# A change to a kernel

A Trainium2 kernel in raw Bass. Each change is traced through the code before it is run; then its result is given, and at the end why.

## The inputs

From the reference program:

~~~python
D_MODEL = 1024
BATCH = 1
SEQ = 256
DEPTH = 2
N_A_LAYERS = DEPTH // 2
N_B_LAYERS = DEPTH - N_A_LAYERS
N_DENSE = (DEPTH + 1) // 2
N_MOE = DEPTH // 2
NORM_EPS = 1e-6
MLSTM_HEADS = 4
MLSTM_DQK = D_MODEL // (2 * MLSTM_HEADS)
MLSTM_DV = D_MODEL // MLSTM_HEADS
MLSTM_CHUNK = 64
MLSTM_PROJ = MLSTM_HEADS * (2 * MLSTM_DQK + 2 * MLSTM_DV + 2)
MLSTM_SPLITS = (MLSTM_HEADS * MLSTM_DQK,
                2 * MLSTM_HEADS * MLSTM_DQK,
                2 * MLSTM_HEADS * MLSTM_DQK + MLSTM_HEADS * MLSTM_DV,
                2 * MLSTM_HEADS * MLSTM_DQK + 2 * MLSTM_HEADS * MLSTM_DV,
                2 * MLSTM_HEADS * MLSTM_DQK + 2 * MLSTM_HEADS * MLSTM_DV + MLSTM_HEADS)
ATT_HEADS = 8
ATT_KV_HEADS = 2
HEAD_DIM = D_MODEL // ATT_HEADS
MOBA_BLOCK = 256
MOBA_TOPK = 3
QUERY_BLOCK = 128
ROPE_THETA = 500000.0
ROT_DIM = HEAD_DIM // 4
D_FF = 2816
N_EXPERTS = 8
TOP_K_EXPERTS = 2
D_EXPERT = 3584
kernel_name = 'yoco_mlstm_moba_moe_block'
def setup_inputs(seed: int = 0) -> dict:
    key = jax.random.key(seed)
    ks = jax.random.split(key, 20)
    f32 = jnp.float32
    def w(k, shape, fan_in):
        return jax.random.normal(k, shape, f32) * (fan_in ** -0.5)
    def g(k, shape):
        return 1.0 + 0.02 * jax.random.normal(k, shape, f32)
    x = jax.random.normal(ks[0], (BATCH, SEQ, D_MODEL), f32)
    b_i = 0.1 * jax.random.normal(ks[3], (N_A_LAYERS, MLSTM_HEADS), f32)
    b_f = jnp.linspace(3.0, 6.0, MLSTM_HEADS, dtype=f32)[None, :] + 0.1 * jax.random.normal(ks[4], (N_A_LAYERS, MLSTM_HEADS), f32)
    return {
        'x': x,
        'mlstm_norm': g(ks[1], (N_A_LAYERS, D_MODEL)),
        'mlstm_w_in': w(ks[2], (N_A_LAYERS, D_MODEL, MLSTM_PROJ), D_MODEL),
        'mlstm_b_if': jnp.stack([b_i, b_f], axis=1),
        'mlstm_out_norm': g(ks[5], (N_A_LAYERS, MLSTM_HEADS * MLSTM_DV)),
        'mlstm_w_out': w(ks[6], (N_A_LAYERS, MLSTM_HEADS * MLSTM_DV, D_MODEL), MLSTM_HEADS * MLSTM_DV),
        'ffn_norm': g(ks[7], (DEPTH, D_MODEL)),
        'dense_w_gu': w(ks[8], (N_DENSE, D_MODEL, 2 * D_FF), D_MODEL),
        'dense_w_down': w(ks[9], (N_DENSE, D_FF, D_MODEL), D_FF),
        'moe_router': w(ks[10], (N_MOE, D_MODEL, N_EXPERTS), D_MODEL),
        'moe_w_gu': w(ks[11], (N_MOE, N_EXPERTS, D_MODEL, 2 * D_EXPERT), D_MODEL),
        'moe_w_down': w(ks[12], (N_MOE, N_EXPERTS, D_EXPERT, D_MODEL), D_EXPERT),
        'kv_norm': g(ks[13], (D_MODEL,)),
        'kv_w': w(ks[14], (D_MODEL, 2 * ATT_KV_HEADS * HEAD_DIM), D_MODEL),
        'moba_norm': g(ks[15], (N_B_LAYERS, D_MODEL)),
        'moba_w_q': w(ks[16], (N_B_LAYERS, D_MODEL, ATT_HEADS * HEAD_DIM), D_MODEL),
        'moba_w_o': w(ks[17], (N_B_LAYERS, ATT_HEADS * HEAD_DIM, D_MODEL), ATT_HEADS * HEAD_DIM),
        'final_norm': g(ks[18], (D_MODEL,)),
    }
def setup_inputs(seed=0):
    import zlib
    import numpy as np
    out = dict(_drawn_inputs(seed))
    spreads = {}
    factors = {'kv_norm': 3.171, 'moba_norm': 3.458, 'final_norm': 2.904}
    for name, (base, spread) in spreads.items():
        noise = np.random.default_rng([zlib.crc32(name.encode()), seed]).standard_normal(out[name].shape)
        drawn = base * np.exp(spread * noise) if base else spread * noise
        out[name] = __import__('jax').numpy.asarray(drawn.astype(out[name].dtype))
    for name, factor in factors.items():
        out[name] = (out[name] * factor).astype(out[name].dtype)
    return out
~~~

## The kernel

This version passes the check below. Parts that the changes do not touch are left out, as marked.

~~~python
from contextlib import ExitStack
import concourse.bass as bass
from concourse import mybir
ALU = mybir.AluOpType
ACT = mybir.ActivationFunctionType
F32 = mybir.dt.float32
F32R = mybir.dt.float32r
I32 = mybir.dt.int32
AX = mybir.AxisListType.X
P = 128
EPS = 1e-6
FAR = 1e30
D = 1024
S = 256
TT = S // P
KT = D // P
MH, MK, MV = 4, 128, 256
# ... lines 18 to 51 left out
PV_BANK = [(0, 7), (1, 2), (3, 4), (5, 6)]
# ... lines 53 to 57 left out
def yoco_block(nc, x_in, mlstm_norm, w_in, b_if, out_norm, w_out, ffn_norm, w_gu, w_down, router,
               e_gu, e_down, kv_norm, kv_w, moba_norm, w_q, w_o, final_norm, rope, out):
    with ExitStack() as ctx:
        def sem(name):
            return ctx.enter_context(nc.semaphore(name))
        def keep(name, shape, dt=F32):
            return ctx.enter_context(nc.sbuf_tensor(name, shape, dt))
        raw = keep("raw", [P, RAW, UNIT])
        wh = keep("wh", [P, SPL, UNIT], F32R)
        wl = keep("wl", [P, SPL, UNIT], F32R)
        x = keep("x", [P, TT, D])
        xr = keep("xr", [P, TT, D])
        xh = keep("xh", [P, KT, S], F32R)
        xl = keep("xl", [P, KT, S], F32R)
        ident = keep("ident", [P, P])
        ones = keep("ones", [P, P])
        onerow = keep("onerow", [MH, S])
        zero = keep("zero", [P, 512], F32R)
        before = keep("before", [P, P])
        late_st = keep("late_st", [P, S])
        late_ts = keep("late_ts", [P, S])
        iota_s = keep("iota_s", [P, SLOTS])
        iota_e = keep("iota_e", [P, TT, NE])
        iota_e8 = keep("iota_e8", [P, TT, NE])
        sel = keep("sel", [MH, MH, P])
        grows = keep("grows", [48, P])
        gains = keep("gains", [P, 48])
        cs = keep("cs", [P, TT, 2, HALF])
        bif = keep("bif", [MH, 2])
        ss = keep("ss", [P, TT])
# ... lines 88 to 93 stand in the diff
        gmoe = keep("gmoe", [P, D])
        phase = ExitStack()
        def sb(name, shape, dt=F32):
            return phase.enter_context(nc.sbuf_tensor(name, shape, dt))
        graw = sb("graw", [P, KT, 2 * MH])
        gh = sb("gh", [P, KT, 2 * MH], F32R)
        gl = sb("gl", [P, KT, 2 * MH], F32R)
        qT = sb("qT", [P, MH, S])
        kT = sb("kT", [P, MH, S])
        v = sb("v", [P, TT, MH, MV + 1])
        sigo = sb("sigo", [P, TT, D])
        gsb = sb("gsb", [P, TT, 2 * MH])
        rows = sb("rows", [MH, 9, S])
        cols = sb("cols", [P, 4, MH])
        enm = sb("enm", [P, TT, MH])
        E = sb("E", [P, MH, 384])
        den = sb("den", [P, TT, MH])
        rden = sb("rden", [P, TT, MH])
# ... lines 112 to 117 stand in the diff
        f_h = sb("f_h", [P, TT, FC])
        f_hth = sb("f_hth", [P, 2, S], F32R)
        f_htl = sb("f_htl", [P, 2, S], F32R)
        phase.close()
        yh2 = sb("yh2", [P, KT, S], F32R)
        yl2 = sb("yl2", [P, KT, S], F32R)
        kvs = sb("kvs", [P, TT, 2 * KVH * HD])
        aqT = sb("aqT", [P, AH, S])
        akT = sb("akT", [P, KVH, S])
        tmp = sb("tmp", [P, 4, TT, AH, HALF])
# ... lines 128 to 135 left out
        xrh = sb("xrh", [P, TT, D], F32R)
        xrl = sb("xrl", [P, TT, D], F32R)
# ... lines 138 to 146 left out
        ywh = sb("ywh", [SLOTS, D], F32R)
        ywl = sb("ywl", [SLOTS, D], F32R)
# ... lines 149 to 171 left out
        ps = [ctx.enter_context(nc.psum_tensor(f"ps{b}", [P, 512], F32)) for b in range(8)]
# ... lines 173 to 176 left out
        x_here = sem("x_here")
        gn_here = sem("gn_here")
# ... lines 179 to 183 left out
        gains_ready = sem("gains_ready")
        nrm_a = sem("nrm_a")
        nrm_d = sem("nrm_d")
        xr0 = sem("xr0")
# ... lines 188 to 196 left out
        v_one = sem("v_one")
# ... lines 198 to 206 left out
        r_done = sem("r_done")
        z_t = sem("z_t")
        z_cols = sem("z_cols")
        e_nm = sem("e_nm")
        m_bc = sem("m_bc")
        d_done = sem("d_done")
        e_done = sem("e_done")
        s_mm = sem("s_mm")
        p_done = sem("p_done")
        pv_done = sem("pv_done")
# ... lines 217 to 222 stand in the diff
        f_mul = sem("f_mul")
        f_t = sem("f_t")
        f_hi = sem("f_hi")
        f_lo = sem("f_lo")
        kv_out = sem("kv_out")
        aq_out = sem("aq_out")
        k_rope = sem("k_rope")
        q_rope = sem("q_rope")
        k_t = sem("k_t")
        q_t = sem("q_t")
# ... lines 233 to 287 left out
        block = ctx.enter_context(nc.Block())
        @block.sync
        def _(sp):
            def load(n, i, dst, src, after=None):
                if after is not None:
                    sp.wait_ge(lo_split, after)
                sp.dma_start(dst, src).then_inc(raw_full[i % RAW], 16)
            def free(n):
                return n - RAW + 1 if n >= RAW else None
            def load_kn(n, w, col, half, step=None):
                src = rows512(w)[:, 4 * half:4 * half + 4, col:col + 512]
# ... lines 299 to 304 stand in the diff
                    load_kn(U_IN + 2 * j + half, w_in[0], 512 * j, half)
            for j in range(2):
                for half in range(2):
                    load_kn(U_OUT + 2 * j + half, w_out[0], 512 * j, half)
            def ffn_gu(i, after, col):
                sp.wait_ge(lo_split, after)
                sp.dma_start(kc(raw, i % RAW), rows512(w_gu[0])[:, :, bass.ds(col, FC)]
                             ).then_inc(raw_full[i % RAW], 16)
            def ffn_down(i, after, row):
                src = w_down[0][bass.ds(row, FC), :].rearrange("(k p) n -> p k n", p=P)
                sp.wait_ge(lo_split, after)
                sp.dma_start(fn(raw, i % RAW), src).then_inc(raw_full[i % RAW], 16)
            ffn_gu(U_FFN, U_FFN - RAW + 1, 0)
            ffn_gu(U_FFN + 1, U_FFN + 1 - RAW + 1, FF)
            with sp.Fori(0, (NFC - 1) // 2) as it:
# ... lines 320 to 333 left out
            def load_expert(e, q, first, last):
                gu = e_gu[0].rearrange("e (k p) n -> e p k n", p=P)
                dn = e_down[0].rearrange("e (k p) n -> e p k n", p=P)
                for i in range(first, last):
# ... lines 338 to 345 left out
                    sp.wait_ge(lo_split, q * UE + (n - RAW + 1))
                    sp.dma_start(dst, src).then_inc(raw_full[n % RAW], 16)
            with sp.Fori(0, NE) as e:
                load_expert(e, e, 0, UE)
            load_expert(0, NE, 0, 2)
            sp.wait_ge(flag_set, 1)
            over = sp.value_load(flag[0:1, 0:1], min_val=0, max_val=S)
            with sp.If(over > SLOTS):
                load_expert(0, NE, 2, UE)
                with sp.Fori(1, NE) as e:
                    load_expert(e, e + NE, 0, UE)
                load_expert(0, 2 * NE, 0, 2)
            for t in range(TT):
                sp.wait_ge(fin, t + 1)
                sp.dma_start(out_v[:, t, :], xr[:, t, :]).then_inc(stored, 16)
            sp.wait_ge(stored, 16 * TT)
# ... lines 362 to 384 left out
            pool.iota(iota_e8[:], pattern=[[0, TT], [1, NE]], base=NE, channel_multiplier=0,
                      allow_small_or_imprecise_dtypes=True).then_inc(pool_ready, 1)
        @block.scalar
        def _(act):
            def split(i, c=0):
                act.wait_ge(raw_full[i % RAW], 16 * c + 16 * (i // RAW + 1))
                if i >= SPL:
                    act.wait_ge(unit_done, RAW * c + (i - SPL + 1))
                act.activation(wh[:, i % SPL, :], raw[:, i % RAW, :], ACT.Copy).then_inc(hi_split, 1)
            def norm_square(i, tile0):
# ... lines 395 to 401 stand in the diff
                act.activation(dst[:, c, :], ps[TURN_BANKS[k][c // 2]][:, c % 2 * S:c % 2 * S + S], ACT.Copy,
                               scale=gains[:, 8 * gain + c:8 * gain + c + 1]).then_inc(x_hi, 1)
            def turn(k, gain, pairs):
                for m in pairs:
# ... lines 406 to 430 stand in the diff
            act.dma_start(gfin[:], final_norm.partition_broadcast(P)).then_inc(c_late, 16)
            act.wait_ge(unit_done, 2)
            for h in range(MH):
                act.activation(qT[:, h, :], ps[h][:, 0:S], ACT.Copy).then_inc(q_out, 1)
            split(4)
            split(5)
            split(6)
            split(7)
            act.wait_ge(unit_done, 6)
            act.activation(v[:, 0, 0:2, 0:MV], ps[1][:].rearrange("p (h n) -> p h n", h=2), ACT.Copy).then_inc(va_out, 1)
            act.wait_ge(r_abs, 1)
            act.activation(rows[:, 3, :], rows[:, 2, :], ACT.Exp, scale=-1.0).then_inc(r_ln, 1)
# ... lines 443 to 447 left out
            act.activation(v[:, 0, 2:4, 0:MV], ps[3][:].rearrange("p (h n) -> p h n", h=2), ACT.Copy).then_inc(va_out, 1)
            split(10)
            act.wait_ge(z_cols, 1)
            act.activation(enm[:], cols[:, 2:4, :], ACT.Exp, scale=-1.0).then_inc(e_nm, 1)
            split(11)
            act.wait_ge(unit_done, 10)
            for t in range(TT):
                act.activation(sigo[:, t, 0:512], ps[5 + t][:], ACT.Sigmoid).then_inc(o_out, 1)
            split(12)
            for h in range(MH):
                act.wait_ge(d_done, h + 1)
                act.activation(E[:, h, :], E[:, h, :], ACT.Exp, scale=-1.0).then_inc(e_done, 1)
            split(13)
            act.wait_ge(unit_done, 12)
# ... lines 462 to 476 stand in the diff
            split(16)
            turn(2, 2, (0, 1))
            split(17)
            turn(2, 2, (2, 3))
            norm_square(1, (resid, 3))
            norm_root(1)
            split(18)
            def silu_chunk(c, i):
                act.wait_ge(unit_done, RAW * c + (i + 1))
                for t in range(TT):
                    last = act.activation(f_sg[:, t, :], ps[GATE_BANK][:, FC * t:FC * t + FC], ACT.Silu,
                                          scale=rs[:, t:t + 1])
                last.then_inc(f_silu, 1)
# ... lines 490 to 496 stand in the diff
                for jj in range(2):
                    a = U_FFN + 2 + 3 * jj
                    split(a + 2, it)
                    ffn_hi(2 * it + (jj + 1))
                    split(a + 3, it)
                    act.wait_ge(f_mul, 2 * it + (jj + 1))
                    silu_chunk(it, a)
                    split(a + 4, it)
            ffn_hi(NFC)
            split(U_KV + 1)
            turn(3, 3, range(4))
            norm_square(2, (resid, 7))
            norm_root(2)
            split(U_KV + 2)
            for c in range(KT):
# ... lines 512 to 518 stand in the diff
            split(U_KV + 4)
            split(U_KV + 5)
            act.wait_ge(unit_done, U_Q + 2)
            act.activation(xr[:, 0, 0:512], ps[6][:], ACT.Copy, scale=rs[:, 0:1]).then_inc(aq_out, 1)
            split(U_KV + 6)
            act.wait_ge(k_t, 1)
            act.activation(akT[:], ps[4][:].rearrange("p (h s) -> p h s", h=KVH), ACT.Copy).then_inc(kt_out, 1)
            split(U_KV + 7)
            act.wait_ge(unit_done, U_Q + 4)
            act.activation(xr[:, 0, 512:1024], ps[0][:], ACT.Copy, scale=rs[:, 0:1]).then_inc(aq_out, 1)
            split(U_KV + 8)
            for b in (0, 2):
                act.wait_ge(q_t, b + 1)
                act.activation(aqT[:, 2 * b:2 * b + 2, :], ps[b][:].rearrange("p (h s) -> p h s", h=2), ACT.Copy
                               ).then_inc(qt_out, 1)
            for g in range(6):
                act.wait_ge(a_nb, g + 1)
                for h, t, ap in att_heads(g):
                    act.activation(ap, ap, ACT.Exp, bias=nb[:, t, h:h + 1], scale=HD ** -0.5,
                                   accum_out=sm[:, t, h:h + 1])\
                       .then_inc(a_exp, 1)
            for h in range(0, AH, 2):
                act.wait_ge(a_pt, h + 1)
                act.activation(pT[:, h, :], ps[ATT_BANK[h]][:, 0:384], ACT.Copy).then_inc(a_pto, 1)
            for h in range(AH):
                act.wait_ge(a_o, h + 1)
                act.activation(xh[:, h, :], ps[ATT_BANK[h]][:, 0:S], ACT.Copy).then_inc(a_hi, 1)
            split(U_O + 3)
            split(U_O + 4)
            def turn_f32(m):
                act.wait_ge(x_turned, 16 + m + 1)
                for c in (2 * m, 2 * m + 1):
                    act.activation(hnT[:, c, :], ps[TURN_BANKS[4][m]][:, c % 2 * S:c % 2 * S + S], ACT.Copy,
                                   scale=gains[:, 40 + c:40 + c + 1]).then_inc(r_tout, 1)
            turn_f32(0)
            split(U_O + 5)
            norm_square(3, (resid, 11))
            turn_f32(2)
            norm_root(3)
            for t in range(TT):
                act.wait_ge(hn_ready, t + 1)
                act.activation(xrh[:, t, :], xr[:, t, :], ACT.Copy).then_inc(hn_hi, 1)
            act.wait_ge(top_m, 1)
            act.activation(ee[:], dd[:], ACT.Exp).then_inc(top_e, 1)
            def expert_hi(q):
                for b in range(2):
                    act.wait_ge(moe_xg, 2 * q + (b + 1))
                    act.activation(xeh[:, 4 * b:4 * b + 4, :], ps[3 + b][:].rearrange("p (k s) -> p k s", k=4),
                                   ACT.Copy).then_inc(moe_xh, 1)
            expert_hi(0)
            def expert(q):
                c = (UE // RAW) * q
                def hidden_hi(j):
                    act.wait_ge(moe_t, NEC * q + (j + 1))
                    act.activation(hth[:], ps[2][:].rearrange("p (k s) -> p k s", k=4), ACT.Copy).then_inc(moe_hth, 1)
                for i in range(UE):
# ... lines 575 to 582 left out
                    if (kind, j, half) == ("u", 2, 1):
                        act.wait_ge(moe_pt, q + 1)
                        act.activation(phT[:], ps[7][:, 0:S], ACT.Copy).then_inc(moe_ptr, 1)
# ... lines 586 to 588 left out
                    split(U_MOE + i + 2, c)
                act.wait_ge(unit_done, UE * q + (U_MOE + UE))
                act.wait_ge(moe_w, q + 1)
                for b in range(2):
                    act.activation(ywh[:, 512 * b:512 * b + 512], ps[5 + b][:], ACT.Copy, scale=wcol[:, 0:1]
                                   ).then_inc(moe_yh, 1)
            with act.Fori(0, NE) as e:
                expert(e)
            act.wait_ge(flag_set, 1)
            over = act.value_load(flag[0:1, 0:1], min_val=0, max_val=S)
# ... lines 599 to 605 stand in the diff
            links = [0]
            def link(ins):
                links[0] += 1
                ins.then_inc(chain, 1)
                dve.wait_ge(chain, links[0])
            def split(i, c=0):
                dve.wait_ge(hi_split, RAW * c + (i + 1))
                dve.tensor_tensor(wl[:, i % SPL, :], raw[:, i % RAW, :], f32(wh[:, i % SPL, :]), ALU.subtract
                                  ).then_inc(lo_split, 1)
            def norm_sum(i, tile1=None):
                if tile1 is not None:
                    dve.wait_ge(*tile1)
# ... lines 618 to 626 stand in the diff
                                         in1=f32(hi[:, c, :]), op0=ALU.mult, op1=ALU.subtract).then_inc(x_lo, 1)
            def turn(k, gain, pairs):
                for m in pairs:
                    dve.wait_ge(x_hi, 8 * k + 2 * m + 2)
                    turn_lo(k, 2 * m, xh, xl, gain)
                    turn_lo(k, 2 * m + 1, xh, xl, gain)
            def add(t, n, bank):
                dve.tensor_tensor(x[:, t, 512 * n:512 * n + 512], x[:, t, 512 * n:512 * n + 512], ps[bank][:],
                                  ALU.add).then_inc(resid, 1)
            dve.memset(eps[:], EPS).then_inc(v_one, 1)
            dve.memset(f32(zero[:]), 0.0).then_inc(v_one, 1)
            dve.memset(v[:, :, :, MV:MV + 1], 1.0).then_inc(v_one, 1)
            norm_sum(0, (x_here, 16 * TT))
            norm_rs(0)
            dve.tensor_scalar(xr[:, 1, :], x[:, 1, :], rs[:, 1:2], None, ALU.mult).then_inc(xr1, 1)
# ... lines 642 to 649 stand in the diff
            dve.wait_ge(g_hi, 1)
            dve.tensor_tensor(gl[:], graw[:], f32(gh[:]), ALU.subtract).then_inc(g_lo, 1)
            split(4)
            dve.wait_ge(unit_done, 4)
            for h in range(MH):
                dve.tensor_copy(kT[:, h, :], ps[4 + h][:, 0:S]).then_inc(k_out, 1)
            split(5)
            dve.wait_ge(g_mm, 1)
            dve.tensor_copy(gsb[:], ps[0][:, 0:16].rearrange("p (t g) -> p t g", t=TT)).then_inc(g_sb, 1)
            split(6)
            dve.wait_ge(unit_done, 6)
            dve.tensor_copy(v[:, 1, 0:2, 0:MV], ps[2][:].rearrange("p (h n) -> p h n", h=2)).then_inc(vd_out, 1)
            dve.wait_ge(g_rows, 1)
            dve.tensor_scalar(rows[:, 0, :], ps[0][0:MH, 0:S], bif[:, 0:1], None, ALU.add).then_inc(r_done, 1)
            link(dve.tensor_scalar(rows[:, 1, :], ps[0][0:MH, S:2 * S], bif[:, 1:2], None, ALU.add))
            dve.scalar_tensor_tensor(out=rows[:, 2, :], in0=rows[:, 1, :], scalar=-1.0, in1=rows[:, 1, :],
                                     op0=ALU.mult, op1=ALU.max).then_inc(r_abs, 1)
            split(7)
            dve.wait_ge(r_ln, 2)
            link(dve.scalar_tensor_tensor(out=rows[:, 5, :], in0=rows[:, 1, :], scalar=0.0, in1=rows[:, 4, :],
                                          op0=ALU.min, op1=ALU.subtract))
            dve.wait_ge(pool_ready, POOL_ALL)
            link(dve.tensor_tensor_scan(rows[:, 6, :], onerow[:], rows[:, 5, :], 0.0, ALU.mult, ALU.add))
            dve.wait_ge(r_done, 1)
            link(dve.tensor_tensor(rows[:, 7, :], rows[:, 0, :], rows[:, 6, :], ALU.subtract))
            link(dve.tensor_tensor_scan(rows[:, 8, :], rows[:, 7, :], rows[:, 7, :], 0.0, ALU.max, ALU.max))
            dve.tensor_tensor(rows[:, 0, :], rows[:, 6, :], rows[:, 8, :], ALU.add).then_inc(r_done, 1)
            split(8)
            dve.wait_ge(unit_done, 8)
            dve.tensor_copy(v[:, 1, 2:4, 0:MV], ps[4][:].rearrange("p (h n) -> p h n", h=2)).then_inc(vd_out, 1)
# ... lines 680 to 690 left out
                dve.scalar_tensor_tensor(out=E[:, h, S:S + P], in0=mb[:, P:S], scalar=cols[:, 1, h:h + 1],
                                         in1=late_st[:, 0:P], op0=ALU.subtract, op1=ALU.max).then_inc(d_done, 1)
            split(12)
            split(13)
            for h in range(MH):
                dve.wait_ge(s_mm, h + 1)
                dve.wait_ge(e_done, h + 1)
                dve.scalar_tensor_tensor(out=E[:, h, :], in0=ps[3 + h][:, 0:384], scalar=MK ** -0.5, in1=E[:, h, :],
                                         op0=ALU.mult, op1=ALU.mult).then_inc(p_done, 1)
            dve.wait_ge(e_nm, 1)
# ... lines 701 to 719 stand in the diff
            dve.wait_ge(unit_done, 14)
            for t in range(TT):
                add(t, 0, 4 + t)
            split(16)
            turn(2, 2, (0, 1))
            split(17)
            dve.wait_ge(unit_done, 16)
            for t in range(TT):
                add(t, 1, 6 + t)
            norm_sum(1, (resid, 4))
            turn(2, 2, (2, 3))
# ... lines 731 to 733 left out
            def ffn_mul(j, up):
                dve.wait_ge(f_silu, j)
                dve.wait_ge(unit_done, up)
                for t in range(TT):
                    last = dve.scalar_tensor_tensor(out=f_h[:, t, :], in0=ps[UP_BANK][:, FC * t:FC * t + FC],
                                                    scalar=rs[:, t:t + 1], in1=f_sg[:, t, :], op0=ALU.mult,
                                                    op1=ALU.mult)
# ... lines 741 to 757 left out
            for t in range(TT):
                add(t, 0, Y_BANK[t][0])
            dve.wait_ge(unit_done, U_KV)
            for t in range(TT):
                add(t, 1, Y_BANK[t][1])
            norm_sum(2, (resid, 8))
            turn(3, 3, range(4))
# ... lines 765 to 771 left out
            def rope_rotate(full, n_heads):
                a, b = full[:, :, :, 0:HALF], full[:, :, :, HALF:ROT]
                for g in range(TT):
# ... lines 775 to 777 left out
                    dve.tensor_tensor(w[0], a[:, g], cos, ALU.mult)
                    dve.tensor_tensor(w[1], b[:, g], sin, ALU.mult)
                    dve.tensor_tensor(w[2], b[:, g], cos, ALU.mult)
                    link(dve.tensor_tensor(w[3], a[:, g], sin, ALU.mult))
                    dve.tensor_tensor(a[:, g], w[0], w[1], ALU.subtract)
                    last = dve.tensor_tensor(b[:, g], w[2], w[3], ALU.add)
                    if g == 0:
                        link(last)
# ... lines 786 to 790 left out
            dve.tensor_scalar(xr[:, 1, 0:512], ps[7][:], rs[:, 1:2], None, ALU.mult).then_inc(aq_out, 1)
# ... lines 792 to 794 left out
            dve.tensor_scalar(xr[:, 1, 512:1024], ps[1][:], rs[:, 1:2], None, ALU.mult).then_inc(aq_out, 1)
            dve.wait_ge(aq_out, 4)
            rope_rotate(xr[:].rearrange("p t (h d) -> p t h d", h=AH), AH).then_inc(q_rope, 1)
# ... lines 798 to 802 left out
            for g in range(6):
# ... lines 804 to 807 left out
                link(dve.tensor_tensor(scg, ps[ATT_SBANK[g]][:].rearrange("p (h s) -> p h s", h=heads), mask, ALU.add))
                link(dve.tensor_reduce(mx[:, t, h0:h0 + heads], scg, AX, ALU.max))
                dve.tensor_scalar(nb[:, t, h0:h0 + heads], mx[:, t, h0:h0 + heads], -HD ** -0.5, None, ALU.mult
                                  ).then_inc(a_nb, 1)
            count = 0
            for g in range(6):
# ... lines 814 to 816 left out
                link(dve.reciprocal(rsm[:, t, h0:h0 + heads], sm[:, t, h0:h0 + heads]))
                scg = sc[:, g, :].rearrange("p (h s) -> p h s", h=heads)
                dve.tensor_tensor(scg, scg, rsm[:, t, h0:h0 + heads].unsqueeze(2).to_broadcast([P, heads, n]), ALU.mult
# ... lines 820 to 828 left out
            for t in range(TT):
                add(t, 0, 2 + t)
            split(U_O + 4)
            def turn_f32(m):
                dve.wait_ge(x_turned, 16 + m + 1)
                for c in (2 * m, 2 * m + 1):
                    dve.tensor_scalar(hnT[:, c, :], ps[TURN_BANKS[4][m]][:, c % 2 * S:c % 2 * S + S],
                                      gains[:, 40 + c:40 + c + 1], None, ALU.mult).then_inc(r_tout, 1)
# ... lines 837 to 839 left out
            for t in range(TT):
                add(t, 1, 4 + t)
# ... lines 842 to 845 left out
            for t in range(TT):
                dve.scalar_tensor_tensor(out=xr[:, t, :], in0=x[:, t, :], scalar=rs[:, t:t + 1], in1=gmoe[:],
                                         op0=ALU.mult, op1=ALU.mult).then_inc(hn_ready, 1)
            dve.wait_ge(r_mm, 1)
            for t in range(TT):
                last = dve.tensor_scalar(lg[:, t, :], ps[2][:, NE * t:NE * t + NE], rs[:, t:t + 1], None, ALU.mult)
            link(last)
            def wide(col):
                return col[:].unsqueeze(2).to_broadcast([P, TT, NE])
            def first_max(src, m, i, oh):
                link(dve.tensor_reduce(m[:], src[:], AX, ALU.max))
                link(dve.tensor_tensor(eq[:], src[:], wide(m), ALU.is_equal))
                link(dve.scalar_tensor_tensor(out=cand[:], in0=eq[:], scalar=-float(NE), in1=iota_e8[:],
                                              op0=ALU.mult, op1=ALU.add))
                link(dve.tensor_reduce(i[:], cand[:], AX, ALU.min))
                link(dve.tensor_tensor(oh[:], iota_e[:], wide(i), ALU.is_equal))
            first_max(lg, m1, i1, oh1)
            link(dve.scalar_tensor_tensor(out=l2[:], in0=oh1[:], scalar=-3e38, in1=lg[:], op0=ALU.mult, op1=ALU.add))
            first_max(l2, m2, i2, oh2)
            dve.tensor_tensor(msk[:], oh1[:], oh2[:], ALU.add).then_inc(top_d, 1)
            dve.tensor_tensor(dd[:], m2[:], m1[:], ALU.subtract).then_inc(top_m, 1)
            dve.wait_ge(hn_hi, TT)
            dve.tensor_tensor(xrl[:], xr[:], f32(xrh[:]), ALU.subtract).then_inc(hn_lo, 1)
            dve.wait_ge(rk_mm, 1)
            dve.wait_ge(top_d, 1)
            link(dve.scalar_tensor_tensor(out=eq[:], in0=ps[5][:, 0:2 * NE].rearrange("p (t e) -> p t e", t=TT),
                                          scalar=1.0, in1=msk[:], op0=ALU.add, op1=ALU.mult))
            link(dve.tensor_scalar(rank[:, 0:NE, :], eq[:].rearrange("p t e -> p e t"), -1.0, None, ALU.add))
            dve.tensor_scalar(rank[:, NE, :], rank[:, 0, :], -float(SLOTS), None, ALU.add)
            link(dve.tensor_reduce(most[:], ps[5][:, 2 * NE:3 * NE], AX, ALU.max))
# ... lines 876 to 887 left out
            link(dve.tensor_scalar(w2[:], ee[:], 1.0, None, ALU.add))
            link(dve.reciprocal(w1[:], w2[:]))
            link(dve.tensor_tensor(w2[:], ee[:], w1[:], ALU.mult))
            dve.tensor_tensor(cmb[:], oh1[:], wide(w1), ALU.mult)
            link(dve.tensor_tensor(cmb2[:], oh2[:], wide(w2), ALU.mult))
            link(dve.tensor_tensor(cmb[:], cmb[:], cmb2[:], ALU.add))
            cmb_et = cmb[:].rearrange("p t e -> p e t")
            link(dve.tensor_copy(cw[:, :, :, 0], cmb_et))
# ... lines 896 to 902 left out
            def expert(q, e):
# ... lines 904 to 908 left out
                for i in range(UE):
# ... lines 910 to 912 left out
                    if (kind, half) == ("u", 1):
                        dve.wait_ge(unit_done, UE * q + (U_MOE + i))
                        dve.wait_ge(moe_silu, NEC * q + (j + 1))
                        dve.tensor_tensor(hh[:], sg[:], ps[1][:], ALU.mult).then_inc(moe_h, 1)
                    if (kind, j, half) == ("d", 1, 1):
                        dve.wait_ge(moe_ptr, q + 1)
                        dve.tensor_reduce(wcol[:], ps[7][:, S:S + 2], AX, ALU.add).then_inc(moe_w, 1)
# ... lines 920 to 926 left out
                for b in range(2):
                    dve.wait_ge(moe_yh, 2 * q + (b + 1))
                    dve.scalar_tensor_tensor(out=ywl[:, 512 * b:512 * b + 512], in0=ps[5 + b][:],
                                             scalar=wcol[:, 0:1], in1=f32(ywh[:, 512 * b:512 * b + 512]),
                                             op0=ALU.mult, op1=ALU.subtract).then_inc(moe_yl, 1)
                dve.wait_ge(moe_bank, 4 * q + 4)
                for k in range(4):
                    t, n = k // 2, k % 2
                    dve.wait_ge(moe_sc, 4 * q + (k + 1))
                    xs = x[:, t, 512 * n:512 * n + 512]
                    dve.tensor_tensor(xs, xs, ps[SC_BANK[k]][:], ALU.add).then_inc(moe_bank, 1)
# ... lines 938 to 942 left out
            with dve.If(over > SLOTS):
                dve.tensor_scalar(rank[:], rank[:], -float(SLOTS), None, ALU.add).then_inc(flag_set, 1)
# ... lines 945 to 950 left out
            for t in range(TT):
                dve.scalar_tensor_tensor(out=xr[:, t, :], in0=x[:, t, :], scalar=rs[:, t:t + 1], in1=gfin[:],
                                         op0=ALU.mult, op1=ALU.mult).then_inc(fin, 1)
        @block.tensor
        def _(pe):
# ... lines 956 to 968 left out
            def turn(k, m, src):
                bank = ps[TURN_BANKS[k][m]]
                for c in (2 * m, 2 * m + 1):
                    for t in range(TT):
                        last = pe.transpose(bank[:, c % 2 * S + t * P:c % 2 * S + (t + 1) * P],
                                            src[:, t, c * P:(c + 1) * P], ident[:])
                last.then_inc(x_turned, 1)
            pe.wait_ge(pool_ready, POOL_ALL)
            pe.wait_ge(gn_here, 16 * 6)
            pe.transpose(ps[0][:, 0:48], grows[:], ident[0:48, 0:48]).then_inc(gains_t, 1)
            pe.wait_ge(xr0, 1)
            pe.wait_ge(xr1, 1)
            for m in range(4):
                turn(0, m, xr)
            pe.wait_ge(gains_ready, 1)
# ... lines 984 to 1013 left out
            for a, (row, t) in enumerate([(7, 0), (7, 1), (0, 0), (0, 1)]):
# ... lines 1015 to 1034 left out
                pe.matmul(ps[3 + h][:, S:S + P], kT[:, h, P:S], qT[:, h, P:S], start=True, stop=True
                          ).then_inc(s_mm, 1)
            pe.wait_ge(v_one, 3)
            for h in range(MH):
                pe.wait_ge(p_done, MH if h >= 2 else h + 1)
                if h == 0:
                    pe.wait_ge(d_done, MH)
                if h == 1:
                    pe.wait_ge(o_out, 4)
                pe.matmul(ps[PV_BANK[h][0]][:, 0:MV + 1], E[:, h, 0:P], v[:, 0, h, :], start=True, stop=True
                          ).then_inc(pv_done, 1)
# ... lines 1046 to 1056 stand in the diff
                        turn(2, 0, x)
                        turn(2, 1, x)
                    project(U_OUT + 2 * n + half, half, (4 + 2 * n, 5 + 2 * n), xh, xl)
            pe.wait_ge(resid, 4)
            turn(2, 2, x)
            turn(2, 3, x)
            def gate_up(i, bank, c=0, turned=None):
                pe.wait_ge(lo_split, RAW * c + (i + 1))
                for t in range(TT):
                    for f in range(KT):
                        if turned is not None and t == 0:
# ... lines 1068 to 1108 left out
            turn(3, 0, x)
            turn(3, 1, x)
            pe.wait_ge(resid, 8)
            turn(3, 2, x)
            turn(3, 3, x)
# ... lines 1114 to 1128 left out
            for h in range(AH):
                for t in range(TT):
                    last = pe.transpose(ps[h // 2][:, (h % 2) * S + t * P:(h % 2) * S + (t + 1) * P],
                                        xr[:, t, h * HD:(h + 1) * HD], ident[:])
# ... lines 1133 to 1157 left out
            for n in range(2):
                for half in range(2):
                    pe.wait_ge(a_lo, 4 * half + 4 if n == 0 else AH)
                    if (n, half) == (1, 1):
                        pe.wait_ge(resid, 10)
                        turn(4, 0, x)
                        turn(4, 1, x)
                    project(U_O + 2 * n + half, half, (2 + 2 * n, 3 + 2 * n), xh, xl)
            pe.wait_ge(resid, 12)
            turn(4, 2, x)
            turn(4, 3, x)
# ... lines 1169 to 1182 left out
            def gather():
                for b in range(2):
                    for kk in range(4):
                        f = 4 * b + kk
                        for t in range(TT):
                            for k, src in enumerate((xrh, xrl)):
# ... lines 1189 to 1254 left out
_INS = ['x', 'mlstm_norm', 'mlstm_w_in', 'mlstm_b_if', 'mlstm_out_norm', 'mlstm_w_out', 'ffn_norm', 'dense_w_gu',
        'dense_w_down', 'moe_router', 'moe_w_gu', 'moe_w_down', 'kv_norm', 'kv_w', 'moba_norm', 'moba_w_q',
# ... lines 1257 to 1262 left out
def kernel(**inputs):
# ... lines 1264 to 1273 left out
    args.append(nc.dram_tensor("out_0_dram", (1, S, D), F32, kind="ExternalOutput").ap())
# ... lines 1275 to 1277 left out
~~~

## The check

Each version is built for the chip and then run in the instruction-level simulator with its race detector on. The run must end, and the outputs must be finite and agree with the reference within bounds. A version can fail by a data race, a semaphore race, a deadlock, NaN or inf, wrong values, a read of memory that it has not written, or a refusal by the build. The simulator fills memory that was never written with NaN and refuses most reads of bytes that still belong to an earlier tile.

## Change 1, to the kernel above

~~~diff
--- before.py
+++ after.py
@@ -88,6 +88,9 @@
         eps = keep("eps", [P, 1])
         warm = keep("warm", [P, 1])
         rms = keep("rms", [P, TT])
+        var = keep("var", [P, TT])
+        r0 = keep("r0", [P, TT])
+        t1 = keep("t1", [P, TT])
         rs = keep("rs", [P, TT])
         rt = keep("rt", [P, KT, NE])
         gfin = keep("gfin", [P, D])
@@ -112,6 +115,10 @@
         hss = sb("hss", [P, TT, MH])
         hrms = sb("hrms", [P, TT, MH])
         hrs = sb("hrs", [P, TT, MH])
+        hvar = sb("hvar", [P, TT, MH])
+        hr0 = sb("hr0", [P, TT, MH])
+        ht1 = sb("ht1", [P, TT, MH])
+        nqs = sb("nqs", [P, TT, MH])
         junk = sb("junk", [P, TT, MH, MV])
         phase.close()
         f_sg = sb("f_sg", [P, TT, FC])
@@ -217,6 +224,7 @@
         rd_done = sem("rd_done")
         h_raw = sem("h_raw")
         h_rms = sem("h_rms")
+        h_rs = sem("h_rs")
         h_norm = sem("h_norm")
         y_half = sem("y_half")
         f_silu = sem("f_silu")
@@ -299,6 +307,8 @@
                 load(n, n, kn(raw, n % RAW), src, free(n))
             for t in range(TT):
                 sp.dma_start(x[:, t, :], x_v[:, t, :]).then_inc(x_here, 16)
+            for k, g in enumerate([mlstm_norm[0], out_norm[0], ffn_norm[0]]):
+                sp.dma_start(grows[8 * k:8 * k + 8, :], g.rearrange("(k p) -> k p", p=P)).then_inc(gn_here, 16)
             sp.wait_ge(gn_here, 16 * 6)
             for j in range(6):
                 for half in range(2):
@@ -395,7 +405,7 @@
                 act.wait_ge(*tile0)
                 act.activation(xr[:, 0, :], x[:, 0, :], ACT.Square, accum_out=ss[:, 0:1]).then_inc(nrm_a, 1)
             def norm_root(i):
-                act.wait_ge(nrm_d, 2 * i + 1)
+                act.wait_ge(nrm_d, 6 * i + 1)
                 act.wait_ge(nrm_a, 2 * i + 1)
                 act.activation(rms[:], ss[:], ACT.Sqrt, scale=1.0 / D, bias=eps[:, 0:1]).then_inc(nrm_a, 1)
             def turn_hi(k, c, dst, gain):
@@ -406,25 +416,27 @@
                     act.wait_ge(x_turned, 4 * k + m + 1)
                     turn_hi(k, 2 * m, xh, gain)
                     turn_hi(k, 2 * m + 1, xh, gain)
-            for k, g in enumerate([mlstm_norm[0], out_norm[0], ffn_norm[0], kv_norm, moba_norm[0],
-                                   ffn_norm[1]]):
+            def gain_rows(k, g):
                 act.dma_start(grows[8 * k:8 * k + 8, :], g.rearrange("(k p) -> k p", p=P)).then_inc(gn_here, 16)
+            act.wait_ge(v_one, 1)
+            act.activation(warm[:], eps[:], ACT.Sqrt)
+            gain_rows(3, kv_norm)
+            gain_rows(4, moba_norm[0])
+            gain_rows(5, ffn_norm[1])
+            norm_square(0, (x_here, 16 * TT))
+            norm_root(0)
+            act.wait_ge(nrm_d, 6)
+            act.activation(xr[:, 0, :], x[:, 0, :], ACT.Copy, scale=rs[:, 0:1]).then_inc(xr0, 1)
+            split(0)
+            act.wait_ge(gains_ready, 1)
+            turn(0, 0, range(4))
             act.dma_start(graw[:], rows512(w_in[0])[:, :, 3072:3080]).then_inc(c_here, 16)
             act.dma_start(bif[:], b_if[0].rearrange("b h -> h b"), allow_slow_non_contiguous=True).then_inc(c_here, 16)
             act.dma_start(cs[:], rope.rearrange("(t p) c h -> p t c h", p=P)).then_inc(c_here, 16)
-            act.wait_ge(v_one, 1)
-            act.activation(warm[:], eps[:], ACT.Sqrt)
-            norm_square(0, (x_here, 16 * TT))
-            norm_root(0)
-            act.wait_ge(nrm_d, 2)
-            act.activation(xr[:, 0, :], x[:, 0, :], ACT.Copy, scale=rs[:, 0:1]).then_inc(xr0, 1)
-            act.wait_ge(gains_ready, 1)
-            turn(0, 0, range(4))
-            split(0)
             split(1)
+            split(2)
             act.wait_ge(c_here, 16 * 3)
             act.activation(gh[:], graw[:], ACT.Copy).then_inc(g_hi, 1)
-            split(2)
             split(3)
             act.dma_start(rt[:], rows512(router[0])).then_inc(c_late, 16)
             act.dma_start(gmoe[:], ffn_norm[1].partition_broadcast(P)).then_inc(c_late, 16)
@@ -462,15 +474,13 @@
             for t in range(TT):
                 act.activation(sigo[:, t, 512:1024], ps[1 + t][:], ACT.Sigmoid).then_inc(o_out, 1)
             split(14)
+            act.activation(warm[:], eps[:], ACT.Sqrt)
             for h in range(MH):
+                act.wait_ge(rd_done, h + 1)
                 for t in range(TT):
-                    act.wait_ge(rd_done, 2 * h + t + 1)
-                    b = PV_BANK[h][t]
-                    act.activation(xr[:, t, h * MV:(h + 1) * MV], ps[b][:, 0:MV], ACT.Copy,
-                                   scale=rden[:, t, h:h + 1]).then_inc(h_raw, 1)
-                    act.activation(junk[:, t, h, :], ps[b][:, 0:MV], ACT.Square, scale=rden[:, t, h:h + 1],
-                                   accum_out=hss[:, t, h:h + 1]).then_inc(h_raw, 1)
-            act.wait_ge(h_raw, 4 * MH)
+                    act.activation(junk[:, t, h, :], ps[PV_BANK[h][t]][:, 0:MV], ACT.Square,
+                                   scale=rden[:, t, h:h + 1], accum_out=hss[:, t, h:h + 1]).then_inc(h_raw, 1)
+            act.wait_ge(h_raw, 2 * MH)
             act.activation(hrms[:], hss[:], ACT.Sqrt, scale=1.0 / MV, bias=eps[:, 0:1]).then_inc(h_rms, 1)
             turn(1, 1, range(4))
             split(15)
@@ -490,7 +500,7 @@
             def ffn_hi(j):
                 act.wait_ge(f_t, j)
                 act.activation(f_hth[:], ps[HT_BANK][:].rearrange("p (k s) -> p k s", k=2), ACT.Copy).then_inc(f_hi, 1)
-            act.wait_ge(nrm_d, 4)
+            act.wait_ge(nrm_d, 12)
             silu_chunk(0, U_FFN)
             split(19)
             with act.Fori(0, (NFC - 1) // 2) as it:
@@ -512,7 +522,7 @@
                 act.wait_ge(x_lo, 24 + c // 2 * 2 + 2)
                 turn_hi(3, c, yh2, 4)
             split(U_KV + 3)
-            act.wait_ge(nrm_d, 6)
+            act.wait_ge(nrm_d, 18)
             act.wait_ge(unit_done, U_Q)
             for t in range(TT):
                 act.activation(kvs[:, t, :], ps[2 + t][:], ACT.Copy, scale=rs[:, t:t + 1]).then_inc(kv_out, 1)
@@ -599,7 +609,7 @@
             with act.If(over > SLOTS):
                 with act.Fori(0, NE) as e:
                     expert(e + NE)
-            norm_square(4, (nrm_d, 9))
+            norm_square(4, (nrm_d, 25))
             norm_root(4)
         @block.vector
         def _(dve):
@@ -618,9 +628,22 @@
                 dve.tensor_tensor_reduce(xr[:, 1, :], x[:, 1, :], x[:, 1, :], 1.0, 0.0, ALU.mult, ALU.add,
                                          ss[:, 1:2]).then_inc(nrm_d, 1)
             def norm_rs(i):
+                dve.wait_ge(nrm_a, 2 * i + 1)
+                dve.wait_ge(nrm_d, 6 * i + 1)
+                dve.tensor_scalar(var[:], ss[:], 1.0 / D, EPS, ALU.mult, ALU.add).then_inc(nrm_d, 1)
                 dve.wait_ge(nrm_a, 2 * i + 2)
-                dve.reciprocal(rs[:], rms[:]).then_inc(nrm_d, 1)
-                dve.wait_ge(nrm_d, 2 * i + 2)
+                newton(rs, rms, r0, t1, var, nrm_d, 6 * i + 2)
+                dve.wait_ge(nrm_d, 6 * i + 6)
+            def newton(r, root, first, t, w, done, n):
+                dve.reciprocal(first[:], root[:]).then_inc(done, 1)
+                dve.wait_ge(done, n + 1)
+                dve.scalar_tensor_tensor(out=t[:], in0=first[:], scalar=-0.5, in1=first[:], op0=ALU.mult,
+                                         op1=ALU.mult).then_inc(done, 1)
+                dve.wait_ge(done, n + 2)
+                dve.tensor_tensor(t[:], t[:], w[:], ALU.mult).then_inc(done, 1)
+                dve.wait_ge(done, n + 3)
+                dve.scalar_tensor_tensor(out=r[:], in0=t[:], scalar=1.5, in1=first[:], op0=ALU.add,
+                                         op1=ALU.mult).then_inc(done, 1)
             def turn_lo(k, c, hi, lo, gain):
                 dve.scalar_tensor_tensor(out=lo[:, c, :], in0=ps[TURN_BANKS[k][c // 2]][:, c % 2 * S:c % 2 * S + S],
                                          scalar=gains[:, 8 * gain + c:8 * gain + c + 1],
@@ -642,8 +665,8 @@
             dve.wait_ge(gains_t, 1)
             dve.tensor_copy(gains[:], ps[0][:, 0:48]).then_inc(gains_ready, 1)
             dve.wait_ge(gains_ready, 1)
+            split(0)
             turn(0, 0, range(4))
-            split(0)
             split(1)
             split(2)
             split(3)
@@ -701,19 +724,25 @@
             for h in range(MH):
                 for t in range(TT):
                     dve.wait_ge(pv_done, 2 * h + t + 1)
-                    nq, d = ps[PV_BANK[h][t]][:, MV:MV + 1], den[:, t, h:h + 1]
-                    link(dve.tensor_scalar(d, nq, -1.0, enm[:, t, h:h + 1], ALU.mult, ALU.max))
-                    link(dve.tensor_scalar(d, nq, d, None, ALU.max))
-                    dve.reciprocal(rden[:, t, h:h + 1], den[:, t, h:h + 1]).then_inc(rd_done, 1)
+                    last = dve.tensor_copy(nqs[:, t, h:h + 1], ps[PV_BANK[h][t]][:, MV:MV + 1])
+                link(last)
+                nq, d = nqs[:, :, h:h + 1], den[:, :, h:h + 1]
+                link(dve.scalar_tensor_tensor(out=d, in0=nq, scalar=-1.0, in1=nq, op0=ALU.mult, op1=ALU.max))
+                link(dve.tensor_tensor(d, d, enm[:, :, h:h + 1], ALU.max))
+                dve.reciprocal(rden[:, :, h:h + 1], d).then_inc(rd_done, 1)
+            dve.wait_ge(rd_done, MH)
+            dve.wait_ge(h_raw, 2 * MH)
+            dve.tensor_scalar(hvar[:], hss[:], 1.0 / MV, EPS, ALU.mult, ALU.add).then_inc(h_rs, 1)
             dve.wait_ge(h_rms, 1)
-            link(dve.reciprocal(hrs[:], hrms[:]))
+            newton(hrs, hrms, hr0, ht1, hvar, h_rs, 1)
+            dve.wait_ge(h_rs, 5)
+            link(dve.tensor_tensor(hrs[:], hrs[:], rden[:], ALU.mult))
             dve.wait_ge(o_out, 4)
-            for t in range(TT):
-                for h in range(MH):
-                    xs = xr[:, t, h * MV:(h + 1) * MV]
-                    dve.scalar_tensor_tensor(out=xs, in0=xs, scalar=hrs[:, t, h:h + 1],
-                                             in1=sigo[:, t, h * MV:(h + 1) * MV], op0=ALU.mult, op1=ALU.mult
-                                             ).then_inc(h_norm, 1)
+            for h in range(MH):
+                for t in range(TT):
+                    dve.scalar_tensor_tensor(out=xr[:, t, h * MV:(h + 1) * MV], in0=ps[PV_BANK[h][t]][:, 0:MV],
+                                             scalar=hrs[:, t, h:h + 1], in1=sigo[:, t, h * MV:(h + 1) * MV],
+                                             op0=ALU.mult, op1=ALU.mult).then_inc(h_norm, 1)
             turn(1, 1, range(4))
             split(14)
             split(15)
@@ -1046,11 +1075,13 @@
                 b = ps[PV_BANK[h][1]][:, 0:MV + 1]
                 pe.matmul(b, E[:, h, P:S], v[:, 0, h, :], start=True, stop=False)
                 pe.matmul(b, E[:, h, S:S + P], v[:, 1, h, :], start=False, stop=True).then_inc(pv_done, 1)
-            pe.wait_ge(h_norm, 8)
             for m in range(4):
+                pe.wait_ge(h_norm, max(2 * m + 2, 2 * (1, 2, 2, 3)[m]))
                 turn(1, m, xr)
             for n in range(2):
                 for half in range(2):
+                    if (n, half) == (0, 0):
+                        pe.wait_ge(h_norm, 8)
                     pe.wait_ge(x_lo, 8 + 4 * half + 4 if n == 0 else 16)
                     if (n, half) == (1, 1):
                         pe.wait_ge(resid, 2)
~~~

### Trace

1. The diff in order.
 - New keeps `var`, `r0`, `t1`, each [128,2]. New phase tensors `hvar`, `hr0`, `ht1`, `nqs`, each [128,2,4]. New semaphore `h_rs`.
 - SP issues three of the six `grows` loads; ACT keeps k = 3, 4, 5. All increment `gn_here`.
 - `norm_root` waits `nrm_d` 6i+1. The fixed waits become 6, 12, 18 and 25.
 - ACT start: warm and gain loads move, `split(0)` precedes `turn(0, ...)`, the `c_here` loads follow it, and `split(2)` precedes `gh`.
 - ACT mLSTM loop drops the `xr` copy and keeps the Square; `h_raw` totals 8.
 - `norm_rs` gains `var` and `newton`.
 - DVE swaps `split(0)` and `turn(0)`.
 - DVE mLSTM: the denominator is batched over t, Newton is applied to `hrs`, and `xr` is written from PSUM, head-major.
 - PE waits `h_norm` per m before `turn(1, m)`.

2. `gn_here`. SP contributes 3 × 16 = 48 and ACT 48. SP and PE wait `16 * 6` = 96, the full total, so the sharing cannot let a partial count through. The Trainium skill's DMA page warns that two transfers in flight on one semaphore can satisfy an intermediate count early; only the total is waited for here. SP writes rows 0–23 and ACT rows 24–47, so all 48 rows read by the gains transpose are written.

3. Can the start hang? SP needs ACT's three loads; ACT issues them after `act.wait_ge(v_one, 1)`, which DVE's first memset meets unconditionally. ACT then does norm 0, `xr0`, and `split(0)`, whose `raw_full` comes from SP after `gn_here` 96. DVE does `xr1`, waits `gains_t` (PE, needing pool and `gn_here` only), sets `gains_ready`, then `split(0)` needs `hi_split` 1. ACT's `split(0)` stands before its `gains_ready` wait and does not depend on DVE's split. Then ACT `turn(0)` waits `x_turned`, and PE needs `xr0` and `xr1`, both already produced. No cycle.

4. Does `split(2)` before `gh` block? If it must wait `unit_done`, DVE's own `split(2)` and `split(3)` stand ahead of its `g_lo`, so the early units could not depend on the gate parts before this change either. `gh` still follows `act.wait_ge(c_here, 16 * 3)`, and the three loads precede that wait on the ACT queue. `bif` is read by DVE after `g_rows`; that PE work lies behind `g_lo`, hence behind `c_here`.

5. `nrm_d` by hand, i = 0: `norm_sum` gives 1, `var` 2, reciprocal 3, t 4, t·w 5, r 6. `newton(..., 6 * i + 2)` has n = 2: waits 3, 4, 5, then `norm_rs` waits 6. For i = 1 the sum gives 7, and the rest 8 to 12; ACT's 12 matches. For i = 2 the end is 18; matches. For i = 4 the sum gives 25; `norm_square(4, (nrm_d, 25))` starts after DVE's read of `x`, as 2·4+1 = 9 did. All increments are DVE's, so no foreign increment can meet a wait.

6. `var` reads `ss` after `nrm_a` 2i+1 (ACT half) and `nrm_d` 6i+1 (own half). The Sqrt reads `ss` too; reads only. The next `ss` write by ACT waits `resid`, produced by DVE after `norm_rs`' final wait, so the old read is complete. `r0`, `t1`, `var` have every same-engine dependency behind a semaphore wait. The formula is (1.5 − 0.5·r0²·var)·r0, the Newton step for 1/sqrt(var) with var = ss/D + EPS; correct. `newton` is defined below `norm_rs` but called only later.

7. Denominator. Per h, the two copies wait `pv_done` 2h+1 and 2h+2, then `link(last)`. Only the second copy increments; is the first finished? DVE is a strict FIFO and the drain starts a next op only after the pipe empties, so the first copy's end precedes the second's completion. Then max(−nq, nq), then max with `enm`, each linked; `enm` is waited by `e_nm` and has shape [128,2,1] per head. Same value as before. `rden` for both t comes with one `rd_done`; four in all, matching ACT's `h + 1`.

8. Squares. ACT reads `ps[PV_BANK[h][t]]` after `rd_done` h+1. DVE at that time copies from banks of later heads; `PV_BANK` holds 0,7,1,2,3,4,5,6, all distinct, so no bank is shared by ACT and DVE. PE writes later heads' banks only. `h_raw` reaches 8 = 2·MH on both waiting sides. DVE waits 8 before touching `ps` again, so the DVE reads of bank 0 follow the ACT reads.

9. `h_rs`: `hvar` 1; newton n = 1 gives 2, 3, 4, 5 with waits 2, 3, 4 and 5. `hrs * rden` is linked before use as scalar. Output is ps·rden·rstd·sigo, as before. The final op has one PSUM tensor input, one SBUF input and an SBUF pointer scalar; legal.

10. `xr` and early turns. `h_norm` is now head-major: 2 after head 0, 8 after head 3. PE waits for m = 0..3: max(2,2)=2, max(4,4)=4, max(6,4)=6, max(8,6)=8. `turn(1, m)` reads columns 256m to 256m+255 of both t, exactly head m. Data are ready.

11. Does PE overwrite a bank DVE still reads? `TURN_BANKS[1]` is in the left-out lines. The factor (1,2,2,3) corresponds to banks freed by heads 0, 1, 1, 2, e.g. banks 0, 1, 2, 3 in `PV_BANK`; each is at most the head count waited. With those, while DVE reads head 1 (banks 1, 2), PE writes and ACT reads a head 0 bank. No printed line contradicts the table. Projection into banks 4 and 5 follows `h_norm` 8 and `x_lo` 12. The older `xr` readers, `turn(0)`, ended before DVE's `turn(0)` via `x_turned` and `x_hi`.

12. Aliasing: phase tensors grow by four 32-byte rows and keeps by three small ones. Later phase tensors overlaying them are written by ACT behind `nrm_d` 12 or by DVE behind its own wait for `nrm_d` 12 in `norm_rs(1)`, after all readers. The space total cannot be formed; growth is tiny. `warm` is rewritten by the same engine after ACT's wait for `nrm_a` 1 in `norm_root(0)`, which the Square behind the first `warm` write raises, and nobody reads it.

13. Forecast: no counter, order or operand fails. The riskiest new access is PE's early `turn(1, m)` beside DVE's PSUM reads, closed by `pe.wait_ge(h_norm, max(2 * m + 2, ...))` as far as printed lines show; the remaining doubt is the unseen bank table and the space total.

Verdict before the run: it passes the check (chance of passing: 86 in 100).

### Result

The version passed the check.

## Why change 1 passed

A near version failed with a data race:

~~~text
RaceCondition: Single-core race (core 0)
READ(ss) without proper synchronization with prior op WRITE(ss) which is DVE instruction #4, but this READ is only synchronized with DVE instructions through #1.
Prior Instruction I-2064 : DVE TENSOR_TENSOR_REDUCE wait:S[x_here]>=32 out=[dt.float32@xr_set+1024:[[2048, 128], [1, 1024]], dt.float32@ss_set+1:[[2, 128], [1, 1]]] in=[dt.float32@x_set+1024:[[2048, 128], [1, 1024]], dt.float32@x_set+1024:[[2048, 128], [1, 1024]], 0, 1] isa_opcode=174 verify=True op_name=TENSOR_TENSOR_REDUCE rd1_en=True subdim=0 shape=CustomDveShape.TTSS imm2=0.0 row=1 perf_max=0 stateful=False 
[cut]
~~~

From that version to this one (the hunks that bear on the fault; 7 others are left out):

~~~diff
--- before.py
+++ after.py
@@ -627,4 +630,5 @@
             def norm_rs(i):
                 dve.wait_ge(nrm_a, 2 * i + 1)
+                dve.wait_ge(nrm_d, 6 * i + 1)
                 dve.tensor_scalar(var[:], ss[:], 1.0 / D, EPS, ALU.mult, ALU.add).then_inc(nrm_d, 1)
                 dve.wait_ge(nrm_a, 2 * i + 2)
~~~

The easiest place to break is the new `dve.tensor_scalar(var[:], ss[:], ...)`. In the earlier kernel DVE never read `ss`: only ACT's Sqrt did, behind `act.wait_ge(nrm_d, 2 * i + 1)`, and DVE read `rms` afterwards. Now DVE reads both columns. Column 0 comes from ACT and is covered by `dve.wait_ge(nrm_a, 2 * i + 1)`. Column 1 comes from DVE's own `tensor_tensor_reduce` and is covered by `dve.wait_ge(nrm_d, 6 * i + 1)`.

In the hunk printed, the near version lacked only that second wait in `norm_rs`. Its message names a WRITE at `ss_set+1` by DVE instruction #4: three memsets precede the reduce. The READ is likely the `var` operation, since the message cuts off before naming it. "Only synchronized with DVE instructions through #1" fits the code: `nrm_a` carries ACT's history, and ACT had waited `v_one` 1, the first memset.

The deciding rule comes from the message and from the Trainium skill's VectorE page: issue order and the DRAIN do not make a same-engine read-after-write safe, and a semaphore wait does. The wait stands for every i: 1, 7, 13, 19, 25. The simulator pass does not settle the chip, which was not run.

The trace in hindsight. The forecast was right. Step 6 decided it: `var` reads `ss` after `nrm_a` 2i+1 and `nrm_d` 6i+1, "own half", the very wait the near version lacked. Step 13 ranked PE's early `turn(1, m)` as riskiest instead.

Step 6 is false for the last norm in "waits `resid`": `norm_square(4, (nrm_d, 25))` waits `nrm_d` 25, which DVE also reaches only after the final wait of `norm_rs(3)`, so its conclusion stands.

Step 7 is false in "the drain starts a next op only after the pipe empties": the VectorE page says a next op that is not held starts earlier.

Step 11 rested on left-out `TURN_BANKS`, guessing banks 0 to 3; step 4 rested partly on left-out `g_rows` and gate matmul lines. Step 9 did not name `dve.wait_ge(rd_done, MH)`, which covers the `rden` read. The pass settles the bank and space doubts for the build and simulator only.

To carry over. When a change makes VectorE read a buffer that only another engine read before, list every writer of each column, VectorE's own included, and check that a semaphore wait covers each one.
